# A change to a kernel

A Trainium2 kernel in raw Bass. Each change is traced through the code before it is run; then its result is given, and at the end why.

## The inputs

From the reference program:

~~~python
D_MODEL = 2048
BATCH = 1
SEQ = 256
DEPTH = 1
N_HEADS = 16
Q_LORA_RANK = 512
KV_LORA_RANK = 512
QK_NOPE_DIM = 128
QK_ROPE_DIM = 64
V_HEAD_DIM = 128
ROPE_THETA = 10000.0
ATTN_WIDTH = N_HEADS * V_HEAD_DIM
Q_BLOCK = 128
POOL_WIDTH = D_MODEL // 2
POOL_WINDOWS = (2, 4, 8, 16)
POOL_GROUPS = len(POOL_WINDOWS)
POOL_GROUP_DIM = POOL_WIDTH // POOL_GROUPS
N_MEM = 256
MEM_HEADS = 4
MEM_HEAD_DIM = D_MODEL // MEM_HEADS
D_FF = 5632
CONV_WIDTH = 3
EPS = 1e-6
IN_SIZES = (Q_LORA_RANK, KV_LORA_RANK, QK_ROPE_DIM, POOL_WIDTH, D_MODEL, D_MODEL)
D_IN = Q_LORA_RANK + KV_LORA_RANK + QK_ROPE_DIM + POOL_WIDTH + 2 * D_MODEL
kernel_name = "hybrid_mla_pool_memxattn_convffn"
_drawn_inputs = setup_inputs
def setup_inputs(seed: int = 0) -> dict:
    key = jax.random.key(seed)
    ks = iter(jax.random.split(key, 40))
    L = DEPTH
    def w(shape, fan_in):
        return jax.random.normal(next(ks), shape, jnp.float32) * fan_in ** -0.5
    def gain(shape):
        return 1.0 + 0.05 * jax.random.normal(next(ks), shape, jnp.float32)
    x = jax.random.normal(next(ks), (BATCH, SEQ, D_MODEL), jnp.float32)
    mem = jax.random.normal(next(ks), (BATCH, N_MEM, D_MODEL), jnp.float32)
    offset = jax.random.randint(next(ks), (BATCH, 1), 0, 4096, jnp.int32)
    positions = (offset + jnp.arange(SEQ, dtype=jnp.int32)[None, :]).astype(jnp.int32)
    return {
        "x": x,
        "mem": mem,
        "positions": positions,
        "g_mix_pre": gain((L, D_MODEL)),
        "w_in": w((L, D_MODEL, D_IN), D_MODEL),
        "g_q_a": gain((L, Q_LORA_RANK)),
        "w_q_b": w((L, Q_LORA_RANK, N_HEADS * (QK_NOPE_DIM + QK_ROPE_DIM)), Q_LORA_RANK),
        "g_kv_a": gain((L, KV_LORA_RANK)),
        "w_kv_b": w((L, KV_LORA_RANK, N_HEADS * (QK_NOPE_DIM + V_HEAD_DIM)), KV_LORA_RANK),
        "w_attn_br": w((L, ATTN_WIDTH, D_MODEL), ATTN_WIDTH),
        "w_pool_grp": w((L, POOL_GROUPS, POOL_GROUP_DIM, POOL_GROUP_DIM), POOL_GROUP_DIM),
        "pool_scale": gain((L, POOL_WIDTH)),
        "w_pool_br": w((L, POOL_WIDTH, D_MODEL), POOL_WIDTH),
        "w_mix_out": w((L, D_MODEL, D_MODEL), D_MODEL),
        "g_mix_post": gain((L, D_MODEL)),
        "g_mem_pre": gain((L, D_MODEL)),
        "g_mem_kv": gain((L, D_MODEL)),
        "w_mem_q": w((L, D_MODEL, D_MODEL), D_MODEL),
        "w_mem_kv": w((L, D_MODEL, 2 * D_MODEL), D_MODEL),
        "w_mem_o": w((L, D_MODEL, D_MODEL), D_MODEL),
        "g_mem_post": gain((L, D_MODEL)),
        "g_ffn_pre": gain((L, D_MODEL)),
        "w_ffn_in": w((L, D_MODEL, 2 * D_FF), D_MODEL),
        "conv_w": w((L, CONV_WIDTH, 2 * D_FF), CONV_WIDTH),
        "conv_b": 0.01 * jax.random.normal(next(ks), (L, 2 * D_FF), jnp.float32),
        "w_ffn_out": w((L, D_FF, D_MODEL), D_FF),
        "g_ffn_post": gain((L, D_MODEL)),
    }
def setup_inputs(seed=0):
    import zlib
    import numpy as np
    out = dict(_drawn_inputs(seed))
    spreads = {}
    factors = {'g_q_a': 7.245, 'g_kv_a': 4.976, 'conv_b': 7.934, 'pool_scale': 7.794}
    for name, (base, spread) in spreads.items():
        noise = np.random.default_rng([zlib.crc32(name.encode()), seed]).standard_normal(out[name].shape)
        drawn = base * np.exp(spread * noise) if base else spread * noise
        out[name] = __import__('jax').numpy.asarray(drawn.astype(out[name].dtype))
    for name, factor in factors.items():
        out[name] = (out[name] * factor).astype(out[name].dtype)
    return out
~~~

## The kernel

This version passes the check below. Parts that the changes do not touch are left out, as marked.

~~~python
from contextlib import ExitStack
import numpy as np
import concourse.bass as bass
from concourse import mybir
ALU = mybir.AluOpType
ACT = mybir.ActivationFunctionType
AX = mybir.AxisListType
F32 = mybir.dt.float32
F32R = mybir.dt.float32r
I32 = mybir.dt.int32
P = 128
NEG = -1.0e30
# ... lines 13 to 15 left out
RAW_SLOTS = 4
AHEAD = 4
# ... lines 18 to 22 left out
def hybrid_layer(nc, a, out, x3_spill):
    S, D = a["x"].shape[1:]
    TT = S // P
# ... lines 26 to 33 left out
    DFF = a["w_ffn_out"].shape[1]
    KF = DFF // P
    NC = 512
    ND = D // NC
    NF = DFF // NC
    QPAIR = 2 * (NOPE + ROPE)
    SCALE = float((NOPE + ROPE) ** -0.5)
    MHD = D // 4
# ... lines 42 to 46 left out
    V_YP = V_GRP + 4
    V_ATT = V_YP + ND * KP // 2
    V_YA = V_ATT + NH // 2 * 12
    V_MIX = V_YA + ND * 8
    V_MKV = V_MIX + ND * 8
    V_MQ = V_MKV + 2 * ND * 8
# ... lines 53 to 59 stand in the diff
    U_MKV = U_MIX + ND
    U_MQ = U_MKV + 2 * ND
    U_MO = U_MQ + ND
    U_FIN = U_MO + ND
    U_FOUT = U_FIN + 1
    T_X, T_Q, T_C, T_D, T_Y, T_O = 0, 8, 10, 12, 16, 20
# ... lines 66 to 73 left out
    N_X, N_Q, N_C, N_MEM, N_Y1, N_X2, N_Y2, N_X3, N_Y3 = range(9)
# ... lines 75 to 77 left out
    def rows(name):
        return a[name][0].rearrange("(k p) n -> p k n", p=P)
# ... lines 80 to 87 left out
    def sb(scope, name, shape, dt=F32):
        return scope.enter_context(nc.sbuf_tensor(name, shape, dt))
    def sem(name):
        return ctx.enter_context(nc.semaphore(name))
    raw = sb(ctx, "raw", [P, RAW_SLOTS, 2, 2 * NC])
    whi = sb(ctx, "whi", [P, AHEAD, 2 * NC], F32R)
    wlo = sb(ctx, "wlo", [P, AHEAD, 2 * NC], F32R)
# ... lines 95 to 98 left out
    part = sb(ctx, "part", [P, 9, TT, 4])
# ... lines 100 to 102 left out
    rstd = sb(ctx, "rstd", [P, 9, TT])
# ... lines 104 to 146 left out
    pairs.close()
    mix.close()
    memp = ExitStack()
    memk = sb(memp, "memk", [P, KD, S])
    memv = sb(memp, "memv", [P, TT, D])
    kch = sb(memp, "kch", [P, TT, NC])
    mmax = sb(memp, "mmax", [P, TT])
    mnmax = sb(memp, "mnmax", [P, TT])
    msum = sb(memp, "msum", [P, TT])
    mrsum = sb(memp, "mrsum", [P, TT])
    memp.close()
# ... lines 158 to 173 stand in the diff
    gpost3 = asum[:, :, :, :].rearrange("p m j s -> p (m j s)")
    a_sb = asum[:, 0, :, :].rearrange("p j s -> p (j s)").rearrange("p (t n) -> p t n", t=TT)
    ones = cu[:, 0, 0:P]
    rdiag = cu[:, 1, :].rearrange("p (t s) -> p t s", t=TT)
    mq_sb = bufY[:, :, 0:NC]
    mv_sb = bufY[:, :, NC:2 * NC]
# ... lines 180 to 182 left out
    psum = ctx.enter_context(nc.psum_tensor("bank", [P, 8, 512], F32))
    bank = [psum[:, i, :] for i in range(8)]
    acc = bank[0:2]
    tr = bank[2:4]
# ... lines 187 to 189 left out
    FIRST = ((0, 4), (2, 6))
    w_loaded = [sem(f"w_loaded{s}") for s in range(RAW_SLOTS)]
    hi_done, lo_done, w_used = sem("hi_done"), sem("lo_done"), sem("w_used")
    acc0_ready = sem("acc0_ready")
    acc_out = [sem("acc0_out"), sem("acc1_out")]
    t_filled, t_hi, t_out = sem("t_filled"), sem("t_hi"), sem("t_out")
    at_filled, at_out = sem("at_filled"), sem("at_out")
    x_in = [sem(f"x_in{q}") for q in range(ND)]
    gm_in, g_in, c_in, pos_in = sem("gm_in"), sem("g_in"), sem("c_in"), sem("pos_in")
    ident_ok, consts_ok, pm_ok, pm_step = sem("ident_ok"), sem("consts_ok"), sem("pm_ok"), sem("pm_step")
    part_zero = sem("part_zero")
    sq_done, sum_done, var_done, std_done, rstd_done = (sem(n) for n in (
        "sq_done", "sum_done", "var_done", "std_done", "rstd_done"))
    rope_step, trig_ok, abs_ok, rope_ok, ang_ok = (sem(n) for n in (
        "rope_step", "trig_ok", "abs_ok", "rope_ok", "ang_ok"))
    s_filled, s_max, s_nmax, s_exp, s_rsum, s_norm = (sem(n) for n in (
        "s_filled", "s_max", "s_nmax", "s_exp", "s_rsum", "s_norm"))
    mp_ok, kpe_zero, kpe_copied = sem("mp_ok"), sem("kpe_zero"), sem("kpe_copied")
    mrg_mul, mrg_ok = sem("mrg_mul"), sem("mrg_ok")
    mem_in, x_again, gpost_in = sem("mem_in"), sem("x_again"), sem("gpost_in")
    y_gained, res_done = sem("y_gained"), sem("res_done")
    mv_ok, m_filled, m_max, m_nmax, m_exp, m_rsum, m_norm = (sem(n) for n in (
        "mv_ok", "m_filled", "m_max", "m_nmax", "m_exp", "m_rsum", "m_norm"))
    mpT_filled, mpT_out = sem("mpT_filled"), sem("mpT_out")
    spill, x3_in, stored = sem("spill"), sem("x3_in"), sem("stored")
    ga_filled, conv_step, gconv, uconv, gelu_ok, f_mul, f_hi, f_lo = (sem(n) for n in (
# ... lines 216 to 221 stand in the diff
        return 8 + X3_ORDER.index((j, t)) + 1
    def normed(n, t=TT - 1):
        return n + 1 + (t if n in (N_Y2, N_Y3) else 0) + (1 if n > N_Y2 else 0)
    def filled(f):
        return f + 1 if isinstance(f, int) and f < T_Y else f + 1 - 4
    def width(v):
        if V_KPE <= v < V_GRP:
# ... lines 229 to 236 stand in the diff
    def kpe_halves(v):
        both = whi[:, v % AHEAD, 0:8 * ROPE].rearrange("p (k n) -> p k n", n=2 * ROPE)
        src = raw[:, (v // 2) % RAW_SLOTS, v % 2, 0:4 * ROPE].rearrange("p (k n) -> p k n", n=ROPE)
        return both[:, :, 0:ROPE], both[:, :, ROPE:2 * ROPE], src
    SQ = {}
    count = 0
# ... lines 243 to 248 stand in the diff
        def load(c, cs, src, n, kts=4):
            s = cs % RAW_SLOTS
            if not (isinstance(c, int) and c < RAW_SLOTS):
                sp.wait_ge(lo_done, 2 * c - 2 * RAW_SLOTS + 2)
            if n == NC:
                dst = raw[:, s, :, :].rearrange("p u (k n) -> p (u k) n", n=n)[:, 0:kts, :]
                sp.dma_start(dst, src).then_inc(w_loaded[s], 32)
            else:
                per = kts // 2
                for h in range(2):
                    dst = raw[:, s, h, 0:per * n].rearrange("p (k n) -> p k n", n=n)
                    sp.dma_start(dst, src[:, h * per:(h + 1) * per, :]).then_inc(w_loaded[s], 16)
        def x_quarter(q):
            sp.dma_start(bufX[:, :, q * NC:(q + 1) * NC], tok[:, :, q * NC:(q + 1) * NC]).then_inc(x_in[q], 16)
# ... lines 263 to 269 left out
        for name, row, k in (("g_mem_pre", G_MEM, KD), ("g_mem_kv", G_MEMKV, KD), ("g_ffn_pre", G_FFN, KD),
                             ("g_q_a", G_Q, KL), ("g_kv_a", G_KV, KL), ("pool_scale", G_POOL, KP)):
            sp.dma_start(grow[row:row + k, :], a[name][0].rearrange("(k p) -> k p", p=P)).then_inc(g_in, 16)
        sp.dma_start(crow[:, 0:3, :], a["conv_w"][0].rearrange("c (f p) -> f c p", p=P)).then_inc(c_in, 16)
        sp.dma_start(crow[:, 3, :], a["conv_b"][0].rearrange("(f p) -> f p", p=P)).then_inc(c_in, 16)
# ... lines 275 to 283 left out
        with sp.Fori(0, ND // 2) as i:
            for m in range(2):
                for j in range(2):
                    load(V_YP // 2 + 4 * i + 2 * m + j, 2 * m + j,
                         rows("w_pool_br")[:, 4 * j:4 * j + 4, bass.ds(i * 2 * NC + m * NC, NC)], NC)
        with sp.Fori(0, NH // 4) as i:
            for m in range(2):
                c = V_ATT // 2 + 12 * i + 6 * m
                load(c, 6 * m, w_qb[:, :, bass.ds(i * 2 * QPAIR + m * QPAIR, QPAIR)], QPAIR)
                load(c + 1, 6 * m + 1, w_kvb[:, :, bass.ds(i * 2 * NC + m * NC, NC)], NC)
                for j in range(4):
                    load(c + 2 + j, 6 * m + 2 + j,
                         w_in[:, 4 * j:4 * j + 4, bass.ds(i * NC + (C_GA, C_GP)[m], NC)], NC)
        for name, v, n in (("w_attn_br", V_YA, ND), ("w_mix_out", V_MIX, ND), ("w_mem_kv", V_MKV, 2 * ND),
                           ("w_mem_q", V_MQ, ND), ("w_mem_o", V_MO, ND)):
            with sp.Fori(0, n) as i:
                column(v // 2 + 4 * i, rows(name), i * NC)
# ... lines 301 to 312 stand in the diff
            sp.dma_start(outtok[:, t, o], y3[:, t, o]).then_inc(stored, 16)
        sp.wait_ge(stored, 16 * 8)
    @block.gpsimd
    def _(pool):
        pool.memset(ident[:, :], 0.0).then_inc(pm_step, 1)
# ... lines 318 to 321 left out
        for j in range(HALF):
            last = pool.memset(invf[:, j:j + 1], float(freq[j]))
        last.then_inc(consts_ok, 1)
        pool.memset(kpe[:, :, :], 0.0).then_inc(kpe_zero, 1)
        for g, w in enumerate(WINDOWS):
            pool.memset(pm1[:, g, :], 1.0 / w)
            last = pool.memset(pm0[:, g, w - 1:S], 1.0 / w)
            for t in range(w - 1):
                last = pool.memset(pm0[:, g, t:t + 1], 1.0 / (t + 1))
        last.then_inc(pm_step, 1)
        pool.wait_ge(pm_step, 2)
        n = 2
        for g, w in enumerate(WINDOWS):
            for pm, queries in ((pm0, S), (pm1, P)):
# ... lines 336 to 343 left out
                pool.tensor_tensor(pm[:, g, 0:P], pm[:, g, 0:P], ident[:, :], ALU.subtract).then_inc(pm_ok, 1)
        pool.memset(mask[:, :], 0.0).then_inc(mp_ok, 1)
        pool.wait_ge(mp_ok, 1)
        for b in (0, 2):
            last = pool.affine_select(out=mask[:, b * P:(b + 1) * P], in_=mask[:, b * P:(b + 1) * P],
                                      compare_op=ALU.is_ge, fill=NEG, base=0, pattern=[[-1, P]],
                                      channel_multiplier=1)
            last.then_inc(consts_ok, 1)
        with pool.Fori(0, ND) as i:
            for t in range(TT):
                pool.wait_ge(acc_out[t], U_ATT + 6 * i + 6)
                ya = bufY[:, t, bass.ds(i * NC, NC)]
                pool.tensor_tensor(ya, ya, gp_sb[:, t, :], ALU.mult).then_inc(mp_ok, 1)
        def post(n, y, gain, k, cols=ND):
            pool.wait_ge(gpost_in, 16 * (k + 1))
            for j in range(cols):
                for t in range(TT):
                    pool.wait_ge(sq_done, SQ[n] + 2 * j + t + 1)
                    ya = y[:, t, j * NC:(j + 1) * NC]
# ... lines 363 to 371 left out
    def _(pe):
        def half(t, vs, lhs, kts, n, u, first, last):
            s = vs % AHEAD
            if first and not (isinstance(u, int) and u == 0):
                pe.wait_ge(acc_out[t], u)
            for kk, k in enumerate(kts):
                hi, lo = lhs(0, k)[:, t * P:(t + 1) * P], lhs(1, k)[:, t * P:(t + 1) * P]
                wh, wl = whi[:, s, kk * n:(kk + 1) * n], wlo[:, s, kk * n:(kk + 1) * n]
                f, l = first and kk == 0, last and kk == len(kts) - 1
                pe.matmul(acc[t][:, 0:n], hi, wh, start=f, stop=False)
                pe.matmul(acc[t][:, 0:n], hi, wl, start=False, stop=False)
                mm = pe.matmul(acc[t][:, 0:n], lo, wh, start=False, stop=l)
            return mm
        def unit(v, vs, lhs, kts, n, u, first, last):
            pe.wait_ge(lo_done, v + 1)
            mm = half(0, vs, lhs, kts, n, u, first, last)
            if last:
                mm.then_inc(acc0_ready, 1)
            half(1, vs, lhs, kts, n, u, first, last).then_inc(w_used, 1)
# ... lines 391 to 485 left out
        for g in range(4):
# ... lines 487 to 491 left out
            for j in range(2):
                dst = four[g][:, j * S:(j + 1) * S]
                for c in range(2):
                    o = c * 2 * P + j * P
                    wh, wl = whi[:, s, o:o + P], wlo[:, s, o:o + P]
# ... lines 497 to 516 left out
        with pe.Fori(0, NH // 4) as i:
            for m in range(2):
                v, u, f = V_ATT + 24 * i + 12 * m, U_ATT + 6 * i + 3 * m, A_PAIR + 10 * i + 5 * m
                pair, fs = 2 * i + m, A_PAIR + 5 * m
                for k in range(12):
# ... lines 522 to 546 left out
                    if k in (7, 8):
                        h = k - 7
                        pe.wait_ge(at_out, f + 3)
                        for t in range(TT):
                            w = (t + 1) * P
                            dst = sc[h][:, t * P:t * P + w]
# ... lines 553 to 563 left out
                    if k == 11:
                        pe.wait_ge(at_out, f + 5)
                        t_wait(T_O + pair)
                        for h in range(2):
                            vcol = slice((2 * h + 1) * P, (2 * h + 2) * P)
                            dst = tr[(T_O + m) % 2]
# ... lines 570 to 722 left out
        def turned(v, vs, m, k):
            pe.wait_ge(lo_done, v + 1)
            s = vs % AHEAD
            for kk in range(2):
                kt = 2 * k + kk
                for j in range(4):
                    dst = bank[FIRST[m][j // 2] + j % 2]
# ... lines 730 to 734 left out
            mm.then_inc(w_used, 1)
        def ffn_turn(i, first):
            for k in range(4 if first else 0, 16):
# ... lines 738 to 741 left out
                else:
                    if not first and k == 0:
                        pe.wait_ge(gconv, 2 * i)
                    if not first and k == 8:
                        pe.wait_ge(uconv, 2 * i)
# ... lines 747 to 753 left out
        for t in range(TT):
            for k in range(4):
                if t == 0:
                    pe.wait_ge(lo_done, V_FIN + k + 1)
                if k % 2 == 0:
                    pe.wait_ge(t_out, T_X3 + 2 * t + k // 2 + 1)
                mm = half(t, k, lhsA, (2 * k, 2 * k + 1), NC, U_FIN, k == 0, False)
                if t == 1:
                    mm.then_inc(w_used, 1)
                if (t, k) in X3_FILL:
                    x3_fill(X3_FILL.index((t, k)) + 2)
                if t == 1 and k == 0:
                    x3_fill(4)
                    x3_fill(5)
        ffn_turn(0, True)
# ... lines 769 to 796 stand in the diff
        def hi(v, vs):
            if isinstance(v, int) and v >= N_UNITS:
                return
            c = (vs // 2) % RAW_SLOTS
            turn = v // 8 if isinstance(v, int) else None
            act.wait_ge(w_loaded[c], 32 * (turn + 1))
            if v >= AHEAD:
                act.wait_ge(w_used, v - AHEAD + 1)
            if isinstance(v, int) and V_KPE <= v < V_GRP:
                his, _, src = kpe_halves(v)
                act.activation(his, src, ACT.Copy).then_inc(hi_done, 1)
                return
            w = width(v)
            act.activation(whi[:, vs % AHEAD, 0:w], raw[:, c, vs % 2, 0:w], ACT.Copy).then_inc(hi_done, 1)
        def hi_at(base, i, per, k):
            ks = base + k + AHEAD
            c = (ks // 2) % RAW_SLOTS
            if isinstance(i, int):
                v = ks + per * i
                if v < N_UNITS:
                    hi(v, v)
                return
            act.wait_ge(w_loaded[c], 32 * (ks // 8 + 1) + i * (4 * per))
            act.wait_ge(w_used, base + k + 1 + i * per)
            w = width(ks)
            act.activation(whi[:, ks % AHEAD, 0:w], raw[:, c, ks % 2, 0:w], ACT.Copy).then_inc(hi_done, 1)
        def evac(u, v, dst, n=None, width=NC, func=ACT.Copy):
            if n is not None:
                act.wait_ge(rstd_done, normed(n))
            for t in range(TT):
                if t == 0:
                    act.wait_ge(acc0_ready, u + 1)
                else:
                    act.wait_ge(w_used, v + 1)
                scale = 1.0 if n is None else rstd[:, n, t:t + 1]
                act.activation(dst[t], acc[t][:, 0:width], func, scale=scale).then_inc(acc_out[t], 1)
        def square(n, k, src, dst=None):
# ... lines 834 to 836 left out
            act.activation(sc[0][:, :], src, ACT.Square,
                           accum_out=part[:, n, t, j:j + 1] if dst is None else dst).then_inc(sq_done, 1)
# ... lines 839 to 841 left out
        def square_of(n, t):
            act.wait_ge(sq_done, SQ[n] + 6 + t)
            act.activation(sc[0][:, :], acc[t][:, :], ACT.Square,
                           accum_out=part[:, n, t, ND - 1:ND]).then_inc(sq_done, 1)
        def root_of(n, t):
            act.wait_ge(var_done, normed(n, t))
            act.activation(std[:, n, t:t + 1], var[:, n, t:t + 1], ACT.Sqrt).then_inc(std_done, 1)
        def t_split(f, fs, dst, scale=None, ready=None, banks=tr, gains=gcol):
# ... lines 850 to 856 left out
        def at_copy(f, fs, dst, width=512, parts=P):
# ... lines 858 to 933 left out
        with act.Fori(0, NH // 4) as i:
            for m in range(2):
                v, u, f = V_ATT + 24 * i + 12 * m, U_ATT + 6 * i + 3 * m, A_PAIR + 10 * i + 5 * m
                pair, fs = 2 * i + m, A_PAIR + 5 * m
                for k in range(12):
# ... lines 939 to 954 left out
                    if k in (8, 9):
                        h = k - 8
                        act.wait_ge(s_nmax, 2 * pair + h + 1)
                        for t in range(TT):
                            pr = prob[:, h, t * P:(2 * t + 1) * P]
                            act.activation(pr, pr, ACT.Exp, bias=nmax[:, h, t:t + 1], scale=SCALE,
                                           accum_out=ssum[:, h, t:t + 1]).then_inc(s_exp, 1)
# ... lines 962 to 973 left out
        def branch_out(u, n, v, dst, y):
            for t in range(TT):
                if t == 0:
                    act.wait_ge(acc0_ready, u + n + 1)
                else:
                    act.wait_ge(w_used, v + 1)
                act.activation(dst[t], acc[t][:, :], ACT.Copy).then_inc(acc_out[t], 1)
                act.wait_ge(acc_out[t], u + n + 1)
                act.wait_ge(sq_done, SQ[y] + 2 * n + t)
                act.activation(sc[0][:, :], dst[t], ACT.Square,
                               accum_out=part[:, y, t, bass.ds(n, 1)]).then_inc(sq_done, 1)
        def prewarm(n):
            act.activation(warm[:, :], var[:, n, :], ACT.Sqrt)
        def column(base, u, n, dst, norm, job, y=None):
# ... lines 988 to 994 left out
        def chunk(buf, n):
            return [buf[:, t, bass.ds(n * NC, NC)] for t in range(TT)]
# ... lines 997 to 1012 left out
        column(V_MIX, U_MIX, 0, chunk(bufY, 0), None, mem_squares, y=N_Y1)
# ... lines 1014 to 1019 left out
        column(V_MIX, U_MIX, 1, chunk(bufY, 1), None, mem_split, y=N_Y1)
# ... lines 1021 to 1075 left out
        column(V_MO, U_MO, 0, chunk(bufY, 0), None, last_head, y=N_Y2)
# ... lines 1077 to 1086 left out
        def x3_square(i):
# ... lines 1088 to 1090 left out
            act.activation(sc[0][:, :], bufX[:, t, j * NC:(j + 1) * NC], ACT.Square,
                           accum_out=part[:, N_X3, t, j:j + 1]).then_inc(sq_done, 1)
# ... lines 1093 to 1115 left out
        def up_hi(i, b):
            act.wait_ge(f_mul, 2 * i + b + 1)
            act.activation(gT[:, 0, bass.ds(4 * i + 2 * b, 2), :], cu[:, 2 * b:2 * b + 2, :],
                           ACT.Copy).then_inc(f_hi, 1)
        def ffn_turn(i, first):
            for k in range(16):
# ... lines 1122 to 1126 left out
                elif k % 8 == 7:
                    m = k // 8
                    act.wait_ge(w_used, V_FIN + 16 * i + k + 1)
                    if not first:
                        act.wait_ge((gconv, uconv)[m], 2 * i)
                    for b in range(2):
                        act.activation(asum[:, m, 2 * b:2 * b + 2, :],
                                       psum[:, FIRST[m][b]:FIRST[m][b] + 2, 0:S], ACT.Copy).then_inc(half_out, 1)
# ... lines 1135 to 1137 left out
                if first and k == 9:
                    act.wait_ge(r_filled, 1)
                    act.activation(rtok[:, :], acc[0][:, 0:S], ACT.Copy).then_inc(r_out, 1)
                if first and k == 6:
                    act.wait_ge(res_done, 16)
                    act.dma_start(x3_spill.rearrange("(t p) d -> p t d", p=P), bufX[:, :, :]).then_inc(spill, 16)
                if first and k in (2, 3):
                    x3_square(k + 2)
                if first and k == 4:
                    x3_square(6)
                    x3_square(7)
                if not first and k in (3, 6):
                    up_hi(i - 1, k // 4)
                if k == 13:
                    act.wait_ge(gconv, 2 * i + 2)
                    g = cg[:, :, :].rearrange("p f s -> p (f s)")
                    act.activation(g, g, ACT.Gelu_apprx_tanh).then_inc(gelu_ok, 1)
        ffn_turn(0, True)
# ... lines 1156 to 1186 stand in the diff
            c, w = (vs // 2) % RAW_SLOTS, width(vs)
            dve.wait_ge(hi_done, v + 1)
            if isinstance(v, int) and V_KPE <= v < V_GRP:
                his, los, src = kpe_halves(v)
                dve.tensor_tensor(los, src, f32(his), ALU.subtract).then_inc(lo_done, 1)
                return
            dve.tensor_tensor(wlo[:, vs % AHEAD, 0:w], raw[:, c, vs % 2, 0:w], f32(whi[:, vs % AHEAD, 0:w]),
                              ALU.subtract).then_inc(lo_done, 1)
        def lo_at(base, i, per, k):
            v = base + k + AHEAD + i * per
            if isinstance(v, int) and v >= N_UNITS:
                return
            lo(v, base + k + AHEAD if not isinstance(v, int) else v)
# ... lines 1200 to 1211 left out
        def norm(n, parts, width=D):
            dve.wait_ge(sq_done, SQ[n] + parts)
            dve.tensor_reduce(ssq[:, n, :], part[:, n, :, :], AX.X, ALU.add).then_inc(sum_done, 1)
            dve.wait_ge(sum_done, normed(n))
            dve.tensor_scalar(var[:, n, :], ssq[:, n, :], 1.0 / width, EPS, ALU.mult, ALU.add).then_inc(var_done, 1)
            dve.wait_ge(std_done, normed(n))
            dve.reciprocal(rstd[:, n, :], std[:, n, :]).then_inc(rstd_done, 1)
        def variance_of(n, t):
            o = slice(t, t + 1)
            dve.wait_ge(sq_done, SQ[n] + 6 + t + 1)
            dve.tensor_reduce(ssq[:, n, o], part[:, n, o, :], AX.X, ALU.add).then_inc(sum_done, 1)
            dve.wait_ge(sum_done, normed(n, t))
            dve.tensor_scalar(var[:, n, o], ssq[:, n, o], 1.0 / D, EPS, ALU.mult, ALU.add).then_inc(var_done, 1)
# ... lines 1225 to 1229 left out
        def last_gain(t, y, gain):
            o = slice((ND - 1) * NC, ND * NC)
            dve.tensor_tensor(y[:, t, o], acc[t][:, :], gain[:, o], ALU.mult).then_inc(acc_out[t], 1)
# ... lines 1233 to 1237 left out
        def rotate(xs, ys, first_step, rotations):
            if not isinstance(rotations, int):
                dve.wait_ge(rope_ok, rotations)
            for h, x in enumerate(xs):
# ... lines 1242 to 1246 left out
                last = dve.tensor_tensor(rope_part(h, 1), x1, sinT[:, :, :], ALU.mult)
            last.then_inc(rope_step, 1)
            dve.wait_ge(rope_step, first_step + 1)
            for h, y in enumerate(ys):
                y1, y2 = y[:, :, 0:HALF], y[:, :, HALF:ROPE]
                dve.tensor_tensor(y1, y1, rope_part(h, 0), ALU.subtract)
                last = dve.tensor_tensor(y2, y2, rope_part(h, 1), ALU.add)
# ... lines 1254 to 1479 left out
        def conv(src, dst, col, first_step, done):
# ... lines 1481 to 1488 left out
            for j, (x, y, w) in enumerate(tile):
                dve.wait_ge(conv_step, first_step + j + 3)
                last = dve.scalar_tensor_tensor(out=y[:, 2:S], in0=x[:, 0:S - 2], scalar=w[0], in1=y[:, 2:S],
# ... lines 1492 to 1513 left out
        def up_job(i, k):
            if k in (0, 3):
                halves(i, 1, k // 3)
            if k in (1, 4):
                up_conv(i, k // 3)
            if k in (5, 7):
                up_lo(i, k // 2 - 2)
# ... lines 1521 to 1526 left out
        def r_diag():
            dve.wait_ge(rstd_done, normed(N_X3))
            dve.memset(ones, 1.0).then_inc(rdiag_ok, 1)
            for t in range(TT):
                last = dve.tensor_scalar(rdiag[:, t, :], ident[:, :], rstd[:, N_X3, t:t + 1], None, ALU.mult)
            last.then_inc(rdiag_ok, 1)
        def ffn_turn(i, first):
            for k in range(16):
# ... lines 1535 to 1542 left out
                lo_at(V_FIN, i, 16, k)
                if first and k == 7:
                    r_diag()
                if first and k in (9, 11):
                    b = k // 2 - 4
                    dve.wait_ge(ga_filled, b + 1)
                    conv([sc[b][:, j * S:(j + 1) * S] for j in range(2)], cg[:, 2 * b:2 * b + 2, :], 2 * b, 4 * b,
                         gconv)
                if not first:
                    up_job(i - 1, k)
                    gate_job(i, k)
        ffn_turn(0, True)
# ... lines 1555 to 1584 stand in the diff
    ctx.close()
_INS = ["x", "mem", "positions", "g_mix_pre", "w_in", "g_q_a", "w_q_b", "g_kv_a", "w_kv_b", "w_attn_br",
        "w_pool_grp", "pool_scale", "w_pool_br", "w_mix_out", "g_mix_post", "g_mem_pre", "g_mem_kv", "w_mem_q",
        "w_mem_kv", "w_mem_o", "g_mem_post", "g_ffn_pre", "w_ffn_in", "conv_w", "conv_b", "w_ffn_out", "g_ffn_post"]
def kernel(**inputs):
    import concourse.bacc as _bacc
# ... lines 1591 to 1593 left out
    for name in _INS:
        v = np.ascontiguousarray(inputs[name])
        arrays[f"in_{name}"] = v
        aps[name] = nc.dram_tensor(f"in_{name}", v.shape, mybir.dt.from_np(v.dtype), kind="ExternalInput").ap()
    shape = inputs["x"].shape
    out = nc.dram_tensor("out_x", shape, F32, kind="ExternalOutput").ap()
    spill = nc.dram_tensor("x3_spill", shape[1:], F32, kind="Internal").ap()
# ... lines 1601 to 1603 left out
~~~

## The check

Each version is built for the chip and then run in the instruction-level simulator with its race detector on. The run must end, and the outputs must be finite and agree with the reference within bounds. A version can fail by a data race, a semaphore race, a deadlock, NaN or inf, wrong values, a read of memory that it has not written, or a refusal by the build. The simulator fills memory that was never written with NaN and refuses most reads of bytes that still belong to an earlier tile.

## Change 1, to the kernel above

~~~diff
--- before.py
+++ after.py
@@ -53,7 +53,24 @@
     V_MO = V_MQ + ND * 8
     V_FIN = V_MO + ND * 8
     V_FOUT = V_FIN + 2 * NF * 8
-    N_UNITS = V_FOUT + ND * 24
+    G0, G1 = 3, 4
+    FORMS = ("w11", "w22", "f4", "w21", "f5", "f6", "f7")
+    BRINGS = {"w11": "w11", "w22": "w22", "f4": "w12", "w21": "w21"}
+    SUMS = ("f4", "f5", "f6", "f7")
+    SUM_LEAD = 6
+    def pair_units(p, groups, kinds):
+        forms = iter([(p, g, f) for g in range(groups) for f in FORMS])
+        plain = iter([(p, k, c) for c in range(2) for k in range(2 * groups, KF // 2)])
+        return [next(forms if kind == "F" else plain) for kind in kinds]
+    EACH = "FsFFsFsFFsF"
+    PAIR0 = pair_units(0, G0, "s" * 16 + EACH * G0 + "s" * 4)
+    PAIR1 = pair_units(1, G1, "s" * 4 + EACH * G1 + "s" * 8)
+    FOUT = PAIR0 + PAIR1
+    NU = len(FOUT)
+    START = (0, len(PAIR0), NU)
+    FORM_END = [max(n for n in range(START[p], START[p + 1]) if FOUT[n][2] in FORMS) for p in range(2)]
+    LEFT_END = [max(n for n in range(START[p], START[p + 1]) if FOUT[n][2] == 0) for p in range(2)]
+    N_UNITS = V_FOUT + NU
     U_LAT, U_POOLIN, U_KPE, U_YP, U_ATT = 0, 2, 4, 5, 9
     U_YA = U_ATT + 3 * NH // 2
     U_MIX = U_YA + ND
@@ -158,16 +175,32 @@
     mixmem.close()
     ffn = ExitStack()
     gT = sb(ffn, "gT", [P, 2, KF, S], F32R)
+    rtok = sb(ffn, "rtok", [P, S])
+    dump = sb(ffn, "dump", [P, NC])
     asum = sb(ffn, "asum", [P, 2, 4, S])
-    rtok = sb(ffn, "rtok", [P, S])
     cg = sb(ffn, "cg", [P, 4, S])
     cu = sb(ffn, "cu", [P, 4, S])
     ffn.close()
     life_a.close()
     tail = ExitStack()
     y3 = sb(tail, "y3", [P, TT, D])
-    x3 = sb(tail, "x3", [P, TT, D])
+    last_in = ExitStack()
+    x3 = sb(last_in, "x3", [P, TT, D])
+    last_in.close()
+    xs12 = sb(tail, "xs12", [P, 2, 2, 2 * G1, P], F32R)
+    sb(tail, "gT_stays", [P, 2, KF, S], F32R)
+    sb(tail, "rtok_stays", [P, S])
+    sb(tail, "dump_stays", [P, NC])
+    xs34 = sb(tail, "xs34", [P, 2, 2, 2 * G1, P], F32R)
     tail.close()
+    sums = ExitStack()
+    sb(sums, "y3_stays", [P, TT, D])
+    xf12 = sb(sums, "xf12", [P, 2, 2, 2 * G1, P])
+    sb(sums, "gT_still", [P, 2, KF, S], F32R)
+    sb(sums, "rtok_still", [P, S])
+    sb(sums, "dump_still", [P, NC])
+    xf34 = sb(sums, "xf34", [P, 2, 2, 2 * G1, P])
+    sums.close()
     ccol = cols[:, 0:8 * KF].rearrange("p (c f) -> p c f", c=4)
     gcol = cols[:, 8 * KF:8 * KF + NG]
     gpost = memv[:, 0, :]
@@ -216,6 +249,9 @@
         "ga_filled", "conv_step", "gconv", "uconv", "gelu_ok", "f_mul", "f_hi", "f_lo"))
     half_out, sum_step, rdiag_ok, r_filled, r_out = (sem(n) for n in (
         "half_out", "sum_step", "rdiag_ok", "r_filled", "r_out"))
+    b_loaded = [sem(f"b_loaded{h}") for h in range(2 * RAW_SLOTS)]
+    f_added, xs_step, xs_full, xs_hi, xs_lo, q_copied, y_step = (sem(n) for n in (
+        "f_added", "xs_step", "xs_full", "xs_hi", "xs_lo", "q_copied", "y_step"))
     X3_ORDER = ((0, 0), (1, 0), (0, 1), (1, 1), (2, 0), (2, 1), (3, 0), (3, 1))
     X3_FILL = ((0, 2), (0, 3))
     def x3_at(j, t):
@@ -229,8 +265,6 @@
             return 4 * ROPE
         if V_GRP <= v < V_YP:
             return 4 * P
-        if v >= V_FOUT and (v - V_FOUT) % 6 == 1:
-            return NC
         return 2 * NC
     def f32(ap):
         return ap.bitcast(F32)
@@ -243,6 +277,44 @@
     for n, parts in ((N_X, 8), (N_Q, 2), (N_C, 2), (N_MEM, 8), (N_Y1, 8), (N_X2, 8), (N_Y2, 8), (N_X3, 8), (N_Y3, 8)):
         SQ[n] = count
         count += parts
+    XF = (xf12[:, 0], xf12[:, 1], xf34[:, 0], xf34[:, 1])
+    XS = (xs12[:, 0], xs12[:, 1], xs34[:, 0], xs34[:, 1])
+    B11, B21, B12, B22, Q1, Q6, Q5, Q7 = 0, 1, 4, 5, 2, 3, 6, 7
+    SUM_OF = {(u[0], u[1], u[2]): n for n, u in enumerate(sorted(
+        (u for u in FOUT if u[2] in SUMS), key=FOUT.index))}
+    def released(b):
+        p, g, f = b
+        if f == "w11":
+            return "added", SUM_OF[p, g, "f7"] + 1
+        if f == "w22":
+            return "added", SUM_OF[p, g, "f6"] + 1
+        return "low", V_FOUT + FOUT.index((p, g, {"w12": "f5", "w21": "f7"}.get(f, f))) + 1
+    def released_at(b):
+        kind, n = released(b)
+        return n - V_FOUT - 1 if kind == "low" else FOUT.index(next(u for u in SUM_OF if SUM_OF[u] == n - 1)) - 2
+    BLOCKS = []
+    for n, u in enumerate(FOUT):
+        if n >= 4 and u[2] not in FORMS:
+            BLOCKS.append((n, u))
+        elif u[2] in BRINGS:
+            BLOCKS.append((n - 2 * (u[2] == "f4"), (u[0], u[1], BRINGS[u[2]])))
+    BLOCKS = [b for _, b in sorted(BLOCKS, key=lambda nb: nb[0])]
+    holds = list(range(4)) + [4 - 8, 5 - 8, 6 - 8, 7 - 8]
+    loads = [0] * (2 * RAW_SLOTS)
+    HOME, LANDED, FREE = {}, {}, {}
+    for b in BLOCKS:
+        h = min(range(2 * RAW_SLOTS), key=lambda i: holds[i] if isinstance(holds[i], int) else released_at(holds[i]))
+        FREE[b] = ("low", V_FOUT + holds[h] + 1) if isinstance(holds[h], int) else released(holds[h])
+        holds[h] = b
+        loads[h] += 1
+        HOME[b], LANDED[b] = h, 16 * loads[h]
+    for n in range(4):
+        HOME[FOUT[n]] = n
+    def rawb(b):
+        return raw[:, HOME[b] // 2, HOME[b] % 2, :]
+    def form_at(u):
+        p, g, f = u
+        return rawb((p, g, {"f4": "w11", "f6": "w11", "f5": "w12", "f7": "w21"}.get(f, f)))
     block = ctx.enter_context(nc.Block())
     @block.sync
     def _(sp):
@@ -301,12 +373,25 @@
         with sp.Fori(0, NF) as i:
             for m in range(2):
                 column(V_FIN // 2 + 8 * i + 4 * m, rows("w_ffn_in"), i * NC + m * DFF)
-        with sp.Fori(0, ND) as i:
-            k = 0
-            for j in range(12):
-                kts = (3, 4, 4)[j % 3]
-                load(V_FOUT // 2 + 12 * i + j, j, rows("w_ffn_out")[:, k:k + kts, bass.ds(i * NC, NC)], NC, kts)
-                k += kts
+        w_out = rows("w_ffn_out")
+        for j in range(2):
+            k = 2 * FOUT[2 * j][1]
+            load(V_FOUT // 2 + j, j, w_out[:, k:k + 4, 0:NC], NC)
+        def block_load(b):
+            p, g, f = b
+            if f == 0 or f == 1:
+                k, c = 2 * g, 2 * p + f
+            else:
+                k, c = 4 * g + 2 * (f in ("w21", "w22")), 2 * p + (f in ("w12", "w22"))
+            kind, n = FREE[b]
+            if kind == "low":
+                sp.wait_ge(lo_done, n)
+            else:
+                sp.wait_ge(f_added, n)
+            sp.dma_start(rawb(b).rearrange("p (k n) -> p k n", n=NC),
+                         w_out[:, k:k + 2, c * NC:(c + 1) * NC]).then_inc(b_loaded[HOME[b]], 16)
+        for b in BLOCKS:
+            block_load(b)
         for i, q in enumerate((0, 2, 4, 6, 1, 3, 5, 7)):
             t, o = q % 2, slice(q // 2 * NC, (q // 2 + 1) * NC)
             sp.wait_ge(res_done, 16 + i + 1)
@@ -769,28 +854,75 @@
         pe.wait_ge(r_out, 1)
         with pe.Fori(1, NF) as i:
             ffn_turn(i, False)
-        def lhsG(h, k):
-            return gT[:, h, k, :]
-        def fout(n, first, units=24):
-            k0 = 0
-            for k in range(units):
-                kc = (2, 1, 2, 2, 2, 2)[k % 6]
-                if first and k0 <= 4 * (NF - 1) < k0 + kc:
+        def split3(dst, hi, lo, v, kk, first, last):
+            wh, wl = whi[:, v % AHEAD, kk * NC:(kk + 1) * NC], wlo[:, v % AHEAD, kk * NC:(kk + 1) * NC]
+            pe.matmul(dst, hi, wh, start=first, stop=False)
+            pe.matmul(dst, hi, wl, start=False, stop=False)
+            return pe.matmul(dst, lo, wh, start=False, stop=last)
+        def plain(n, t, opens, closes):
+            p, kp, c = FOUT[n]
+            dst = bank[((B11, B12), (B21, B22))[t][c]]
+            for kk in range(2):
+                hi, lo = (gT[:, h, 2 * kp + kk, t * P:(t + 1) * P] for h in range(2))
+                mm = split3(dst, hi, lo, V_FOUT + n, kk, opens and kk == 0, closes and kk == 1)
+            return mm
+        def formed(n, opens, closes):
+            p, g, f = FOUT[n]
+            dst = bank[{"w11": Q1, "w21": B11, "w22": B12, "f7": B21, "f4": Q5, "f6": Q6, "f5": Q7}[f]]
+            for kk in range(2):
+                if f == "w11":
+                    hi, lo = (gT[:, h, 4 * g + kk, 0:P] for h in range(2))
+                elif f == "w21":
+                    hi, lo = (gT[:, h, 4 * g + 2 + kk, 0:P] for h in range(2))
+                elif f == "f7":
+                    hi, lo = (gT[:, h, 4 * g + 2 + kk, P:S] for h in range(2))
+                else:
+                    x = XS[{"f4": 0, "f6": 1, "f5": 2, "w22": 3}[f]]
+                    hi, lo = (x[:, h, 2 * g + kk, :] for h in range(2))
+                mm = split3(dst, hi, lo, V_FOUT + n, kk, opens and kk == 0, closes and kk == 1)
+            return mm
+        def banks_of(n):
+            p, g, f = FOUT[n]
+            if f in (0, 1):
+                return ((B11, B21), (B12, B22))[f]
+            return ({"w11": Q1, "w21": B11, "w22": B12, "f7": B21, "f4": Q5, "f6": Q6, "f5": Q7}[f],)
+        FREED = {Q6: 1, Q7: 3, Q5: 4, B11: 5, B21: 6, B12: 7, B22: 8}
+        def fout(p, to):
+            span = range(START[p], START[p + 1])
+            begin = {b: min(n for n in span if b in banks_of(n)) for b in range(8)}
+            end = {b: max(n for n in span if b in banks_of(n)) for b in range(8)}
+            for n in range(START[p], to):
+                pe.wait_ge(lo_done, V_FOUT + n + 1)
+                if FOUT[n] == (0, (KF - 4) // 2, 0):
                     pe.wait_ge(f_lo, 2 * NF)
-                unit(V_FOUT + 24 * n + k, k, lhsG, range(k0, k0 + kc), NC, U_FOUT + n, k == 0, k == 23)
-                k0 += kc
+                if FOUT[n] == (0, 0, "w11"):
+                    pe.wait_ge(uconv, 2 * NF)
+                    pe.wait_ge(xs_lo, 4)
+                if FOUT[n] == (1, 3, "w11"):
+                    pe.wait_ge(xs_lo, 8)
+                for b in banks_of(n):
+                    if p == 1 and begin[b] == n:
+                        if b == Q1:
+                            pe.wait_ge(q_copied, 1)
+                        else:
+                            pe.wait_ge(y_step, FREED[b])
+                if FOUT[n][2] in FORMS:
+                    b = banks_of(n)[0]
+                    formed(n, begin[b] == n, end[b] == n).then_inc(w_used, 1)
+                else:
+                    for t, b in enumerate(banks_of(n)):
+                        mm = plain(n, t, begin[b] == n, end[b] == n)
+                    mm.then_inc(w_used, 1)
         pe.wait_ge(f_lo, 2 * NF - 2)
         pe.wait_ge(gconv, 2 * NF)
-        fout(0, True)
-        with pe.Fori(1, ND - 1) as n:
-            fout(n, False)
-        fout(ND - 1, False, 20)
-        for k in range(20, 24):
-            pe.wait_ge(lo_done, V_FOUT + 24 * (ND - 1) + k + 1)
-            mm = half(0, k, lhsG, (KF - 48 + 2 * k, KF - 47 + 2 * k), NC, U_FOUT + ND - 1, False, k == 23)
+        fout(0, START[1])
+        fout(1, NU - 4)
+        for n in range(NU - 4, NU):
+            pe.wait_ge(lo_done, V_FOUT + n + 1)
+            mm = plain(n, 0, False, n == NU - 1)
         mm.then_inc(acc0_ready, 1)
-        for k in range(20, 24):
-            mm = half(1, k, lhsG, (KF - 48 + 2 * k, KF - 47 + 2 * k), NC, U_FOUT + ND - 1, False, k == 23)
+        for n in range(NU - 4, NU):
+            mm = plain(n, 1, False, n == NU - 1)
         mm.then_inc(w_used, 4)
     @block.scalar
     def _(act):
@@ -1156,31 +1288,55 @@
         act.wait_ge(spill, 16)
         with act.Fori(1, NF) as i:
             ffn_turn(i, False)
-        def fout(n, first):
-            for k in range(24):
-                if k == 23:
-                    branch_out(U_FOUT, n, V_FOUT + 24 * n + 23, chunk(y3, n), N_Y3)
-                hi_at(V_FOUT, n, 24, k)
-                if first and k == 0:
-                    act.wait_ge(w_used, V_FOUT)
-                    act.dma_start(x3[:, :, :], x3_spill.rearrange("(t p) d -> p t d", p=P)).then_inc(x3_in, 16)
-                if first and k in (3, 6):
-                    up_hi(NF - 1, k // 4)
-                if first and k == 8:
-                    act.wait_ge(uconv, 2 * NF)
-                    act.dma_start(gpost3, a["g_ffn_post"].broadcast_to([P, D])).then_inc(gpost_in, 16)
-        fout(0, True)
-        with act.Fori(1, ND - 1) as n:
-            fout(n, False)
-        for k in range(20):
-            hi_at(V_FOUT, ND - 1, 24, k)
+        def f_hi_of(n):
+            act.wait_ge(w_used, V_FOUT + n - AHEAD + 1)
+            u = FOUT[n]
+            if u[2] in SUMS:
+                act.wait_ge(f_added, SUM_OF[u] + 1)
+            else:
+                act.wait_ge(b_loaded[HOME[u]], LANDED[u])
+            act.activation(whi[:, n % AHEAD, :], form_at(u), ACT.Copy).then_inc(hi_done, 1)
+        def xs_split(f, j0, j1, nth):
+            act.wait_ge(xs_full, nth)
+            act.activation(XS[f][:, 0, j0:j1, :], XF[f][:, 1, j0:j1, :], ACT.Copy).then_inc(xs_hi, 1)
+        def y_square(j, t, ready):
+            act.wait_ge(y_step, ready)
+            act.wait_ge(sq_done, SQ[N_Y3] + 2 * j + t)
+            act.activation(dump[:, :], y3[:, t, j * NC:(j + 1) * NC], ACT.Square,
+                           accum_out=part[:, N_Y3, t, j:j + 1]).then_inc(sq_done, 1)
+        def q_copy(p):
+            act.wait_ge(w_used, V_FOUT + FORM_END[p] + 1)
+            act.activation(y3[:, 0, 2 * p * NC:(2 * p + 1) * NC], bank[Q1], ACT.Copy).then_inc(q_copied, 1)
+        for n in range(NU):
+            if n + AHEAD < NU:
+                f_hi_of(n + AHEAD)
+            if n in (3, 6):
+                up_hi(NF - 1, n // 4)
+            if n in (10, 11, 12, 13):
+                xs_split((0, 2, 1, 3)[n - 10], 0, 2 * G0, n - 9)
+            if n == FORM_END[0] + 1:
+                q_copy(0)
+            if n == START[1] - 1:
+                y_square(0, 0, 5)
+                y_square(0, 1, 6)
+            if n == START[1] + 1:
+                for i in range(4):
+                    xs_split((0, 2, 1, 3)[i], 2 * G0, 2 * G1, 5 + i)
+            if n == START[1] + 2:
+                y_square(1, 0, 7)
+                y_square(1, 1, 8)
+            if n == FORM_END[1] + 1:
+                act.wait_ge(w_used, V_FOUT + FORM_END[1] + 1)
+                act.dma_start(gpost3, a["g_ffn_post"].broadcast_to([P, D])).then_inc(gpost_in, 16)
+                act.dma_start(x3[:, :, :], x3_spill.rearrange("(t p) d -> p t d", p=P)).then_inc(x3_in, 16)
+                q_copy(1)
+            if n == FORM_END[1] + 4:
+                y_square(2, 0, 8 + 5)
+                y_square(2, 1, 8 + 6)
         prewarm(N_X3)
-        act.wait_ge(acc0_ready, U_FOUT + ND)
-        square_of(N_Y3, 0)
-        root_of(N_Y3, 0)
-        act.wait_ge(w_used, V_FOUT + 24 * ND)
-        square_of(N_Y3, 1)
-        root_of(N_Y3, 1)
+        for t in range(TT):
+            y_square(ND - 1, t, 8 + 7 + t)
+            root_of(N_Y3, t)
     @block.vector
     def _(dve):
         def lo(v, vs):
@@ -1555,30 +1711,140 @@
         dve.wait_ge(r_out, 1)
         with dve.Fori(1, NF) as i:
             ffn_turn(i, False)
-        def fout(n, first):
-            for k in range(24):
-                if not (isinstance(n, int) and n == ND - 1 and k >= 20):
-                    lo_at(V_FOUT, n, 24, k)
-                if first:
-                    up_job(NF - 1, k)
-        fout(0, True)
-        with dve.Fori(1, ND - 1) as n:
-            fout(n, False)
-        for k in range(20):
-            lo_at(V_FOUT, ND - 1, 24, k)
+        def f_lo_of(n):
+            dve.wait_ge(hi_done, V_FOUT + n + 1)
+            dve.tensor_tensor(wlo[:, n % AHEAD, :], form_at(FOUT[n]), f32(whi[:, n % AHEAD, :]),
+                              ALU.subtract).then_inc(lo_done, 1)
+        def f_add(n):
+            p, g, f = FOUT[n]
+            w11, w12, w21, w22 = (rawb((p, g, b)) for b in ("w11", "w12", "w21", "w22"))
+            if f == "f4":
+                dve.wait_ge(b_loaded[HOME[p, g, "w12"]], LANDED[p, g, "w12"])
+                op = dve.tensor_tensor(w11, w11, w12, ALU.add)
+            elif f == "f5":
+                op = dve.tensor_tensor(w12, w12, w22, ALU.add)
+            elif f == "f6":
+                op = dve.tensor_tensor(w11, w11, w22, ALU.add)
+            else:
+                dve.wait_ge(f_added, SUM_OF[p, g, "f6"] + 1)
+                op = dve.tensor_tensor(w21, w21, w11, ALU.add)
+            op.then_inc(f_added, 1)
+        def xs_make(i0, i1, n, batch):
+            def x(h, a_, t):
+                return f32(gT[:, h, 4 * i0:4 * i1, t * P:(t + 1) * P]).rearrange(
+                    "p (i a k) s -> p a i k s", a=2, k=2)[:, a_]
+            def s_(f, h):
+                return XF[f][:, h, 2 * i0:2 * i1, :].rearrange("p (i k) s -> p i k s", k=2)
+            done = 6 * batch
+            if n == 0:
+                dve.wait_ge(w_used, V_FOUT)
+                dve.tensor_tensor(s_(0, 1), x(0, 0, 1), x(0, 1, 1), ALU.subtract)
+                dve.tensor_tensor(s_(0, 0), x(1, 0, 1), x(1, 1, 1), ALU.subtract).then_inc(xs_step, 1)
+            elif n == 1:
+                dve.tensor_tensor(s_(2, 1), x(0, 0, 0), x(0, 0, 1), ALU.subtract)
+                dve.tensor_tensor(s_(2, 0), x(1, 0, 0), x(1, 0, 1), ALU.subtract).then_inc(xs_step, 1)
+            elif n == 2:
+                dve.wait_ge(xs_step, done + 1)
+                dve.tensor_tensor(s_(0, 1), s_(0, 1), s_(0, 0), ALU.add).then_inc(xs_full, 1)
+                dve.wait_ge(xs_step, done + 2)
+                dve.tensor_tensor(s_(2, 1), s_(2, 1), s_(2, 0), ALU.add).then_inc(xs_full, 1)
+            elif n == 3:
+                dve.wait_ge(xs_full, 4 * batch + 1)
+                dve.tensor_tensor(s_(1, 1), s_(0, 1), x(0, 0, 0), ALU.subtract).then_inc(xs_step, 1)
+            elif n == 4:
+                dve.wait_ge(xs_step, done + 3)
+                dve.tensor_tensor(s_(1, 1), s_(1, 1), x(1, 0, 0), ALU.subtract).then_inc(xs_full, 1)
+            elif n == 5:
+                dve.wait_ge(xs_full, 4 * batch + 3)
+                dve.tensor_tensor(s_(3, 1), s_(1, 1), x(0, 1, 0), ALU.add).then_inc(xs_step, 1)
+            elif n == 6:
+                dve.wait_ge(xs_step, done + 4)
+                dve.tensor_tensor(s_(3, 1), s_(3, 1), x(1, 1, 0), ALU.add).then_inc(xs_full, 1)
+            else:
+                f = (0, 2, 1, 3)[n - 7]
+                dve.wait_ge(xs_hi, 4 * batch + n - 6)
+                xs = XS[f][:, :, 2 * i0:2 * i1, :]
+                dve.tensor_tensor(xs[:, 1], XF[f][:, 1, 2 * i0:2 * i1, :], f32(xs[:, 0]), ALU.subtract).then_inc(xs_lo, 1)
+        def combine(p, n):
+            ya, yb = (y3[:, t, 2 * p * NC:(2 * p + 1) * NC] for t in range(TT))
+            yc, ye = (y3[:, t, (2 * p + 1) * NC:(2 * p + 2) * NC] for t in range(TT))
+            if n == 1:
+                dve.wait_ge(q_copied, p + 1)
+                op = dve.tensor_tensor(ye, bank[Q6], ya, ALU.add)
+            elif n == 2:
+                dve.wait_ge(y_step, 8 * p + 1)
+                op = dve.tensor_tensor(yc, bank[Q5], ye, ALU.subtract)
+            elif n == 3:
+                op = dve.tensor_tensor(yb, bank[Q7], ye, ALU.add)
+            elif n == 4:
+                dve.wait_ge(y_step, 8 * p + 3)
+                op = dve.tensor_tensor(ye, bank[Q5], yb, ALU.subtract)
+            elif n == 5:
+                dve.wait_ge(w_used, V_FOUT + max(LEFT_END[p], FORM_END[p]) + 1)
+                op = dve.tensor_tensor(ya, bank[B11], ya, ALU.add)
+            elif n == 6:
+                op = dve.tensor_tensor(yb, bank[B21], yb, ALU.add)
+            elif n == 7:
+                if p == 0:
+                    dve.wait_ge(w_used, V_FOUT + START[1])
+                else:
+                    dve.wait_ge(acc0_ready, U_FOUT + 1)
+                op = dve.tensor_tensor(yc, bank[B12], yc, ALU.add)
+            else:
+                dve.wait_ge(w_used, V_FOUT + START[p + 1])
+                dve.wait_ge(y_step, 8 * p + 4)
+                op = dve.tensor_tensor(ye, bank[B22], ye, ALU.add)
+            op.then_inc(y_step, 1)
+        for n in range(4, SUM_LEAD):
+            if FOUT[n][2] in SUMS:
+                f_add(n)
+        for n in range(NU):
+            if n + AHEAD < NU:
+                f_lo_of(n + AHEAD)
+            if n + SUM_LEAD < NU and FOUT[n + SUM_LEAD][2] in SUMS:
+                f_add(n + SUM_LEAD)
+            if n < 8:
+                up_job(NF - 1, n)
+            elif n < 15:
+                xs_make(0, G0, n - 8, 0)
+                if n > 11:
+                    xs_make(0, G0, n - 5, 0)
+            elif n == 15:
+                xs_make(0, G0, 10, 0)
+            if n in (FORM_END[0] + 2, FORM_END[0] + 3):
+                for i in range(3):
+                    combine(0, 3 * (n - FORM_END[0] - 2) + i + 1)
+            if n == START[1]:
+                combine(0, 7)
+                combine(0, 8)
+                xs_make(G0, G1, 0, 1)
+                xs_make(G0, G1, 1, 1)
+            if START[1] < n <= START[1] + 5:
+                xs_make(G0, G1, n - START[1] + 1, 1)
+            if n == START[1] + 6:
+                for i in range(7, 11):
+                    xs_make(G0, G1, i, 1)
+            if n in (FORM_END[1] + 2, FORM_END[1] + 3):
+                for i in range(3):
+                    combine(1, 3 * (n - FORM_END[1] - 2) + i + 1)
         dve.wait_ge(gpost_in, 16 * 3)
         dve.wait_ge(x3_in, 16)
+        def out_gain(t):
+            o = slice((ND - 1) * NC, ND * NC)
+            dve.wait_ge(y_step, 8 + 7 + t)
+            dve.tensor_tensor(bank[(B12, B22)[t]], y3[:, t, o], gpost3[:, o], ALU.mult).then_inc(acc_out[t], 1)
         def out_residual(j, t):
             if j < ND - 1:
                 residual(N_Y3, 2 * j + t, y3, x3, y3, 14)
                 return
             o = slice(j * NC, (j + 1) * NC)
-            dve.wait_ge(acc_out[t], U_FOUT + ND)
-            dve.scalar_tensor_tensor(out=y3[:, t, o], in0=y3[:, t, o], scalar=rstd[:, N_Y3, t:t + 1],
+            dve.wait_ge(acc_out[t], U_FOUT + 1)
+            dve.scalar_tensor_tensor(out=y3[:, t, o], in0=bank[(B12, B22)[t]], scalar=rstd[:, N_Y3, t:t + 1],
                                      in1=x3[:, t, o], op0=ALU.mult, op1=ALU.add).then_inc(res_done, 1)
         for t in range(TT):
+            combine(1, 7 + t)
+            out_gain(t)
             variance_of(N_Y3, t)
-            last_gain(t, y3, gpost3)
             rstd_of(N_Y3, t)
             for j in range(ND):
                 out_residual(j, t)
~~~

### Trace

1. The hunks, in order.
 - The unit list: FORMS, PAIR0/PAIR1, FOUT, START, FORM_END, LEFT_END and N_UNITS.
 - SBUF scopes: rtok moves; dump is new; xs12/xf12 share the bytes of x3; xs34/xf34 lie over asum, cg and cu.
 - Semaphores b_loaded[8], f_added, xs_step, xs_full, xs_hi, xs_lo, q_copied, y_step.
 - `width` loses its NC case.
 - Bank numbers and the planner for raw half-slots (HOME, LANDED, FREE).
 - sync: block_load of w_ffn_out.
 - PE: split3, plain, formed, fout.
 - ACT: f_hi_of, xs_split, y_square, q_copy.
 - DVE: f_lo_of, f_add, xs_make, combine, out_gain.

2. Unit counts. KF = 44. EACH holds 7 F and 4 s. PAIR0 needs 21 F and 2·16 = 32 s, and its string gives 21 and 16+12+4 = 32. PAIR1 needs 28 and 2·14 = 28, and gives 28 and 4+16+8 = 28. So START = (0, 53, 109), FORM_END = [48, 100], LEFT_END = [15, 83]. No iterator runs dry.

3. Is the algebra right? Write A11, A12, A21, A22 for token half by k half. XF0 = A21−A22, XF2 = A11−A21, XF1 = XF0−A11, XF3 = XF1+A12. The weight sums are f4 = B11+B12, f5 = B12+B22, f6 = B11+B12+B22, f7 = f6+B21. With U = Q1+Q6, `yb` = Q7+U+A22·f7: the B11 coefficient is A21, B21 is A22, and B12 and B22 cancel. `yc` = Q5−U+XF3·B22 gives A11·B12+A12·B22. `ye` = Q5−(Q7+U)+A22 B22 + A21 B12 parts from the plain and formed terms also reduces for the formed groups: Q5−(Q7+U) is already A21·B12+A22·B22, and bank 5 adds only the plain k tiles. The values are right.

4. Are PSUM banks free before their first write? Banks 0, 1, 4, 5 follow `pe.wait_ge(gconv, 2 * NF)`; banks 2, 3, 6, 7 serve no unit before unit 16, (0, 0, "w11"), which waits `uconv, 2 * NF`. In pair 1, FREED waits for the combine step that reads each bank, and Q1 waits for q_copied. Each combine reads one PSUM and one SBUF tensor, which the Trainium skill allows VectorE. Closed.

5. Are raw half-slots reused too early? w11 is released by the f7 add. That add runs on DVE at n = f7−6, after f_lo_of(f6) at the same n, since f6 = f7−2 and AHEAD is 4. f_lo_of waits for hi_done, so ACT has read w11 too. For w22, the f6 add comes after its own lo and after the f5 add. Closed.

6. In-place splits: XS half 0 takes the high part, and half 1 holds the full value until lo overwrites it. XF0 half 1 is read by xs_make 3 at n = 11 before xs_make 7 at n = 12. XF1 is read by xs_make 5 at n = 13 before xs_make 9 at n = 14. cu, cg and asum were last used by up_job, which ends on DVE at n = 7, before xs34 is written at n = 9. Data order holds.

7. Space: dump adds 2048 bytes; the total cannot be formed, because several allocations are left out.

8. Can ACT and DVE keep pace with each other? At the start, units 0–3 are converted, so hi_done = V_FOUT+4. ACT's pass n begins with f_hi_of(n+4), bringing hi_done to V_FOUT+n+5. DVE's pass n begins with f_lo_of(n+4), which does `dve.wait_ge(hi_done, V_FOUT + n + 1)` on the unit number, so V_FOUT+n+5 in the pass's n.

9. First trips. DVE n = 8, 9: xs_make 0, 1. At n = 10 xs_make 2 raises xs_full to 2. ACT at n = 10 runs `xs_split((0, 2, 1, 3)[n - 10], 0, 2 * G0, n - 9)` with nth 1; at n = 11, nth 2. Both are met after DVE's pass 10, whose f_lo_of(14) needs only ACT's pass 10 f_hi_of(14), issued before that pass's split. Closed.

10. ACT n = 12 waits xs_full ≥ 3. DVE n = 12 does f_lo_of(16), fed by ACT's f_hi_of(16) ahead of the split, then xs_make 4, which brings xs_full to 3. xs_make 7 needs xs_hi 1, already there. Closed.

11. ACT n = 13: f_hi_of(17) brings hi_done to V_FOUT+18, then xs_split(3, …, nth = 4) waits xs_full ≥ 4. The fourth increment is in xs_make 6. DVE calls `xs_make(0, G0, n - 8, 0)`, so 6 comes at n = 14; pass 13 runs xs_make 5 (xs_step only) and xs_make 8 (xs_lo only).

12. DVE n = 14 starts with f_lo_of(18), waiting hi_done ≥ V_FOUT+19. Only f_hi_of(18) supplies that, and it stands in ACT's pass 14, behind the blocked xs_split. Could anything else raise either semaphore? xs_full is raised only in xs_make 2, 4 and 6; hi_done has one increment per unit, all from ACT. The Trainium skill states that the ScalarE and VectorE queues are strict FIFO, so neither can pass its wait. ACT waits on DVE and DVE on ACT: a cycle on every schedule.

13. Batch 1 has the same shape: at ACT n = 54 the third split wants xs_full 7, made by DVE in pass 56, while DVE pass 55 needs hi_done from ACT pass 55. It is not reached.

14. PE also starves: unit 16 waits `xs_lo, 4`, which needs xs_make 10. That is downstream of the stall.

15. Weighing: arithmetic, banks and slot reuse close. The space total remains unknown and is a smaller risk, which would show at the build. The ACT/DVE cycle at passes 13 and 14 does not depend on timing, so a hang at the first batch of sums is the forecast.

Verdict before the run: it deadlocks (chance of passing: 3 in 100).

### Result

The version deadlocked.

~~~text
DeadlockException: Deadlock detected!
simulate(): machine quiescent with 53 timeline(s) still parked — deadlock:
  core 0 I-10356: parked on SemWait { wait: SyncWait { sync_type: semaphore, id: 104, ant_name: Some("hi_done"), wait_mode: sem_ge_imm, wait_value: Some(539), wait_reg: None }, receive_overhead_ns: 7 }
  core 0 I-1109: parked on SemWait { wait: SyncWait { sync_type: semaphore, id: 151, ant_name: Some("gpost_in"), wait_mode: sem_ge_imm, wait_value: Some(48), wait_reg: None }, receive_overhead_ns: 8 }
  core 0 I-5231: parked on SemWait { wait: SyncWait { sync_type: semaphore, id: 191, ant_name: Some("xs_lo"), wait_mode: sem_ge_imm, wait_value: Some(4), wait_reg: None }, receive_overhead_ns: 29 }
[cut]
~~~

## Trying a fix

Steps 11 and 12 hold: I-10356 waits `hi_done` 539, which is V_FOUT+19 with V_FOUT likely 520, and `xs_lo` 4 starves PE. Splits must trail their `xs_full` pass. Also, each batch raises `xs_step` only four times, so `done = 6 * batch` demands an unreachable 7.

~~~diff
--- before.py
+++ after.py
@@ -1313,6 +1313,6 @@
             if n in (3, 6):
                 up_hi(NF - 1, n // 4)
-            if n in (10, 11, 12, 13):
-                xs_split((0, 2, 1, 3)[n - 10], 0, 2 * G0, n - 9)
+            if n in (11, 12, 13, 14):
+                xs_split((0, 2, 1, 3)[n - 11], 0, 2 * G0, n - 10)
             if n == FORM_END[0] + 1:
                 q_copy(0)
@@ -1320,5 +1320,5 @@
                 y_square(0, 0, 5)
                 y_square(0, 1, 6)
-            if n == START[1] + 1:
+            if n == START[1] + 5:
                 for i in range(4):
                     xs_split((0, 2, 1, 3)[i], 2 * G0, 2 * G1, 5 + i)
@@ -1736,5 +1736,5 @@
             def s_(f, h):
                 return XF[f][:, h, 2 * i0:2 * i1, :].rearrange("p (i k) s -> p i k s", k=2)
-            done = 6 * batch
+            done = 4 * batch
             if n == 0:
                 dve.wait_ge(w_used, V_FOUT)
~~~

The fourth split now stands in ACT pass 14, after `f_hi_of(18)`, and DVE needs its `xs_hi` only in pass 15. In batch 1 all splits stand in pass 58, where `xs_make` 6 runs, before pass 59 uses them. With `done` 4, the highest `xs_step` wait is 8, exactly what is raised. No memory is added. The tail, the raw planner and left-out lines have not yet run to their end; a race there is the remaining risk. Chance of passing: 84 in 100.

The patched version passed the check.

The pass confirms that no wait is left unmet and that the outputs agree, though not on a chip. It cures both faults and keeps the change. The three hunks were tested only together. In batch 1 the splits stand later than they must: the first three could stand in ACT passes 54, 54 and 56, and now stand in pass 58. "Splits must trail their `xs_full` pass" is too strong: the fourth of batch 0 shares pass 14 with `xs_make` 6. V_FOUT at 520 rests on left-out lines, and the printed part of the message does not show ACT's wait on `xs_full`; that half of the cycle is read from the code.

## Why change 1 failed

An in-order queue may wait for another queue's increment only if it has already issued everything of its own that the other queue needs up to that increment. The Trainium skill's strict FIFO for ScalarE and VectorE gives the rule. Before the change, ACT's conversions ahead of each pass were not followed by a split that depended on a later DVE pass, because there were no `xs_split` and `xs_make` calls.

The second fault has a rule of its own: a base for a later batch has to equal the increments that the earlier batches made. Steps 0, 1, 3 and 5 of `xs_make` raise `xs_step`; steps 2, 4 and 6 raise `xs_full`. The base 6 counts neither. The failing run never reached this wait, so its message could not show it, and the patched run passes through it with the base 4.

Since the two queues are strict FIFO on the chip, the failing version would hang there too.

The trace in hindsight. The forecast of a deadlock was right. Steps 11 and 12 decided it, and both hold.

Step 13 is incomplete. The cycle it names does stand in the code, and the patched version moves those splits too, but another unmet wait comes before it. With the base of 6, `xs_make` step 2 in DVE pass 54 would wait on its own queue for an increment that comes only later in that queue. ACT would then stop at its first split of the batch, wanting `xs_full` 5, not at the third. The trace missed this fault.

Step 8's start value rested on left-out lines, and step 7 left the space total open; the build accepted it.

To carry over. When work is software-pipelined over two in-order queues, list for each pass which waits stand ahead of the increment the other queue needs, and recount the increments per batch behind any base such as `done`.
